# A change to a kernel

A Trainium2 kernel in raw Bass. Each change is traced through the code before it is run; then its result is given, and at the end why.

## The inputs

From the reference program:

~~~python
D_MODEL = 1024
BATCH = 1
SEQ = 256
DEPTH = 2
CHUNK = 64
N_LEFT_CHUNKS = 8
BAND = (N_LEFT_CHUNKS + 1) * CHUNK
HEAD_DIM = 64
N_HEADS_A = 8
N_HEADS_B = 8
A_W = N_HEADS_A * HEAD_DIM
B_W = N_HEADS_B * HEAD_DIM
MIX_W = A_W + B_W
REL_CLIP = 256
Q_BLOCK = 128
LRU_WIDTH = D_MODEL
LRU_BLOCKS = 4
LRU_BLOCK_W = LRU_WIDTH // LRU_BLOCKS
CONV_WIDTH = 4
LRU_C = 8.0
D_FF = -(-(8 * D_MODEL) // (3 * 256)) * 256
RMS_EPS = 1e-6
N_ATTN_LAYERS = (DEPTH + 1) // 2
N_REC_LAYERS = DEPTH // 2
N_ATTN_HEADS = D_MODEL // HEAD_DIM
N_DIFF_HEADS = N_ATTN_HEADS // 4
DIL_GROUPS = ((128, 1), (512, 4), (2048, 16))
HEADS_PER_DIL = (N_ATTN_HEADS - N_DIFF_HEADS) // len(DIL_GROUPS)
N_DIL_HEADS = HEADS_PER_DIL * len(DIL_GROUPS)
DIL_WIDTH = N_DIL_HEADS * HEAD_DIM
DIFF_QK_DIM = HEAD_DIM // 2
DIFF_QK_WIDTH = N_DIFF_HEADS * 2 * DIFF_QK_DIM
DIFF_V_WIDTH = N_DIFF_HEADS * HEAD_DIM
ATTN_IN_WIDTH = 3 * DIL_WIDTH + 2 * DIFF_QK_WIDTH + DIFF_V_WIDTH
BLOCK = 128
HGRN_HEADS = 8
def setup_inputs(seed=0):
    out = dict(first_inputs(seed))
    for name, value in second_inputs(seed + 1).items():
        if name != "x":
            out[name + "_2"] = value
    return out
def setup_inputs(seed=0):
    import zlib
    import numpy as np
    out = dict(_drawn_inputs(seed))
    spreads = {}
    factors = {'rg_b_a': 8.0,
     'rg_b_i': 8.0,
     'attn_norm_2': 7.052,
     'dil_q_gain_2': 8.0,
     'dil_k_gain_2': 8.0,
     'diff_q_gain_2': 4.808,
     'diff_k_gain_2': 5.316,
     'diff_lambda_q2_2': 5.207,
     'diff_lambda_k2_2': 3.546,
     'diff_out_gain_2': 5.576,
     'ffn_norm_2': 3.454,
     'hgrn_norm_2': 4.36,
     'hgrn_lb_logits_2': 3.228,
     'hgrn_out_gain_2': 3.561,
     'moe_norm_2': 3.072}
    for name, (base, spread) in spreads.items():
        noise = np.random.default_rng([zlib.crc32(name.encode()), seed]).standard_normal(out[name].shape)
        drawn = base * np.exp(spread * noise) if base else spread * noise
        out[name] = __import__('jax').numpy.asarray(drawn.astype(out[name].dtype))
    for name, factor in factors.items():
        out[name] = (out[name] * factor).astype(out[name].dtype)
    return out
~~~

## The kernel

This version passes the check below. Parts that the changes do not touch are left out, as marked.

~~~python
from contextlib import ExitStack
import concourse.bass as bass
from concourse import mybir
P = 128
D = 1024
SEQ = 256
KT = D // P
TT = SEQ // P
HD = 64
KEYS = P + SEQ
N_HEADS_A = 8
N_HEADS_B = 8
# ... lines 13 to 43 left out
def build(nc, a, out):
    ctx = ExitStack()
    with ctx:
# ... lines 47 to 52 left out
        ring = sb("ring", [P, NS, SLOT])
# ... lines 54 to 58 left out
        ps = ctx.enter_context(nc.psum_tensor("ps", [P, 8, 512], F32))
        def page(i, n=1):
            if i >= 8:
                flat = ring[:, NS_EARLY:NS, :].rearrange("p s n -> p (s n)")
                return flat[:, (i - 8) * 2048:(i - 8 + n) * 2048]
            return arena[:, i:i + n, :].rearrange("p s n -> p (s n)")
        def page_r(i):
            return arena_r[i][:, :] if i < 8 else ring_r[NS_EARLY + (i - 8) // 2][i % 2][:, :]
        X = page(0).rearrange("p (t d) -> p t d", t=TT)
        HT = page(1).rearrange("p (k t) -> p k t", k=KT)
        XN = page(2).rearrange("p (t d) -> p t d", t=TT)
# ... lines 70 to 74 left out
        ones128 = sb("ones128", [P, P])
        ones64 = sb("ones64", [P, P])
        ones32 = sb("ones32", [P, P])
        before = sb("before", [P, P])
# ... lines 79 to 86 left out
        epscol = sb("epscol", [P, 2])
# ... lines 88 to 271 left out
        def norm_scalar(act, k):
            for t in range(TT):
# ... lines 274 to 277 left out
                nc.scalar.activation(XN[:, t, :], X[:, t, :], ACT.Square,
# ... lines 279 to 340 left out
        def unit_scalar(act, plan, j, nbanks, dst, func=ACT.Copy, scale=1.0):
            u = plan[j][5]
            act.wait_ge(s_unit, u + 1)
            nc.scalar.activation(dst, ps[:, j % nbanks, :], func, scale=scale).then_inc(s_evac, 1)
# ... lines 345 to 354 left out
        def postnorm_scalar(act, m):
            for t in range(TT):
                act.wait_ge(s_y, 2 * m + t + 1)
                nc.scalar.activation(XN[:, 1, :] if t else junk[:, :], Y[:, t, :], ACT.Square,
# ... lines 359 to 379 left out
        silu = page(4)[:, 0:1024].rearrange("p (f t) -> p f t", f=4)
        whole = page(4)[:, 1024:2048].rearrange("p (f t) -> p f t", f=4)
# ... lines 382 to 578 left out
        def setup_gpsimd_first(pool, step):
            step.link(nc.gpsimd.memset(halves[:, :], -0.5))
            nc.gpsimd.memset(epscol[:, :], EPS)
# ... lines 582 to 584 left out
        def setup_gpsimd(pool, step):
# ... lines 586 to 588 left out
            nc.gpsimd.memset(ones128[:, :], 1.0)
# ... lines 590 to 600 left out
            nc.gpsimd.affine_select(out=before[:, :], in_=ones128[:, :], compare_op=ALU.is_gt, fill=0.0, base=0,
# ... lines 602 to 666 left out
        def setup_scalar(act):
# ... lines 668 to 671 left out
            nc.scalar.activation(e24, e24, ACT.Ln, bias=1.0).then_inc(exp_par, 1)
        QK = page(3, 2).rearrange("p (f t) -> p f t", t=SEQ)
        V = page(5).rearrange("p (t d) -> p t d", t=TT)
        OT = page(6).rearrange("p (f t) -> p f t", t=SEQ)
        four = lambda pg: pg[:, 0:4 * KEYS].rearrange("p (h k) -> p h k", h=4)
        A_sc = [four(page(2)), four(page(7))]
        A_w = [four(page(10)), four(page(11))]
        A_na = four(page(8))
        A_bias = page(8, 2)[:, 0:8 * KEYS].rearrange("p (h k) -> p h k", h=8)
        A_pt = page(8, 2)[:, 8 * KEYS:10 * KEYS].rearrange("p (h k) -> p h k", h=2)
# ... lines 682 to 739 left out
        def A_scalar(act, step):
# ... lines 741 to 746 left out
            def evac(j):
# ... lines 748 to 750 left out
                else:
                    f = 2 * (j if j < 4 else j - 2)
                    unit_scalar(act, A_plan, j, 2, QK[:, f:f + 2, :], scale=HD ** -0.5 if f // 4 in (0, 2) else 1.0)
            def exps(b):
                act.wait_ge(a_mx, b + 1)
                for i in range(4):
                    for t, c in enumerate((slice(0, P), slice(P, KEYS))):
                        ins = nc.scalar.activation(A_w[b % 2][:, i, c], A_sc[b % 2][:, i, c], ACT.Exp,
                                                   bias=neg_max[:, t, 4 * b + i:4 * b + i + 1],
                                                   accum_out=sums[:, t, 4 * b + i:4 * b + i + 1])
                ins.then_inc(a_e, 1)
            def softplus(b):
                act.wait_ge(a_na, b - 1)
                step.link(nc.scalar.activation(A_na, A_na, ACT.Exp))
                nc.scalar.activation(A_na, A_na, ACT.Ln, bias=1.0).then_inc(a_ln, 1)
# ... lines 766 to 871 left out
        R_x = page(3, 2)[:, 0:KT * (TAPS + SEQ)].rearrange("p (f t) -> p f t", f=KT)
        tiles = lambda i: page(i).rearrange("p (f t) -> p f t", f=KT)
        R_xc, R_r, R_i, R_gate, R_tau, R_a, R_u, R_y = (tiles(i) for i in (5, 6, 7, 8, 9, 10, 11, 9))
        R_h = page(3).rearrange("p (f t) -> p f t", f=KT)
# ... lines 876 to 899 left out
        def R_scalar(act, step):
# ... lines 901 to 906 left out
            for j in range(KT):
                act.wait_ge(r_gates, j + 1)
                bank = ps[:, 2 + j % 2, :]
                nc.scalar.activation(R_r[:, j, :], bank[:, 0:SEQ], ACT.Sigmoid, bias=column("b_a", j))
                nc.scalar.activation(R_i[:, j, :], bank[:, SEQ:], ACT.Sigmoid, bias=column("b_i", j)).then_inc(r_sig, 1)
            act.wait_ge(r_sig, KT)
            for j in range(KT):
                ins = nc.scalar.activation(R_tau[:, j, :], R_r[:, j, :], ACT.Tanh, scale=decay_neg[:, j:j + 1])
            ins.then_inc(r_tau, 1)
            act.wait_ge(r_tau, 1)
            step.link(nc.scalar.activation(R_u, R_tau, ACT.Ln, bias=1.0))
            nc.scalar.activation(R_u, R_u, ACT.Exp, scale=-1.0).then_inc(r_inv, 1)
            for j in range(KT):
                ins = nc.scalar.activation(R_a[:, j, :], R_r[:, j, :], ACT.Exp, scale=decay_scale[:, j:j + 1])
# ... lines 921 to 923 left out
            nc.scalar.activation(R_u, R_u, ACT.Sqrt, scale=2.0).then_inc(r_mult, 1)
# ... lines 925 to 962 left out
        E_sc = [page(i)[:, 0:3 * KEYS].rearrange("p (n k) -> p n k", n=3) for i in (7, 8, 2)]
        E_pt = page(9)[:, 0:2 * KEYS].rearrange("p (n k) -> p n k", n=2)
        E_sq = page(10).rearrange("p (n k) -> p n k", k=512)
        E_rs = page(11).rearrange("p (n k) -> p n k", k=512)
# ... lines 967 to 979 left out
        def E_tensor(pe):
            norm_tensor(pe, 4)
            def sum_squares(i):
                pe.wait_ge(e_sq, i + 1)
                if i >= 2:
                    pe.wait_ge(e_rt, i - 1)
                nc.tensor.matmul(ps[:, 2 + i % 2, :], (ones32 if i in (6, 7) else ones64)[:, :], E_sq[:, i % 2, :],
                                 start=True, stop=True).then_inc(e_nn, 1)
            pe.wait_ge(const_ok, 2)
            for j in range(12):
                unit_tensor(pe, E_plan, j, 2)
                if j - 1 in E_F:
                    sum_squares(E_F.index(j - 1))
# ... lines 993 to 1039 left out
            sum_squares(8)
            pe.wait_ge(e_qn, 9)
            out_tensor(pe, E_out, OT)
        def E_scalar(act, step):
            norm_scalar(act, 4)
            def squares(i):
                if i >= 2:
                    act.wait_ge(e_nn, i - 1)
                nc.scalar.activation(E_sq[:, i % 2, :], E_rows(i).rearrange("p f t -> p (f t)"), ACT.Square).then_inc(e_sq, 1)
            def root(i):
# ... lines 1050 to 1052 left out
                nc.scalar.activation(E_rs[:, i % 2, :], ps[:, 2 + i % 2, :], ACT.Sqrt, bias=epscol[:, 0:1],
                                     scale=1.0 / (HD // 2 if i in (6, 7) else HD)).then_inc(e_rt, 1)
# ... lines 1055 to 1068 left out
            def exps(g):
                act.wait_ge(e_mx, g + 1)
                sc = E_sc[g % 3]
                for t, c in enumerate(tile_cols):
                    for m in range(1 if g < 4 else 2):
                        v = sc[:, 0:3, c] if g < 4 else sc[:, m, c]
                        k = 2 * g + m
                        ins = nc.scalar.activation(v, v, ACT.Exp, bias=neg_max[:, t, k:k + 1], accum_out=sums[:, t, k:k + 1])
                ins.then_inc(e_e, 1)
            def copies(g):
                c0, hs = heads_before(g), heads_of(g)
                for c in range(c0, c0 + len(hs) + 1):
                    if c < c0 + len(hs):
                        act.wait_ge(e_t, c + 1)
                        if c >= 2:
                            act.wait_ge(e_pv, c - 1)
                        nc.scalar.activation(E_pt[:, c % 2, :], ps[:, 6 + c % 2, 0:KEYS], ACT.Copy).then_inc(e_pt, 1)
                    if c > c0:
                        head = hs[c - 1 - c0]
                        r = slice(HD * (head % 2), HD * (head % 2) + HD)
                        act.wait_ge(e_pv, c)
                        nc.scalar.activation(OT[r, head // 2, :], ps[r, 2 + (c - 1) % 2, 0:SEQ], ACT.Copy).then_inc(e_ot, 1)
            exps(0)
            for g in range(NG):
                if g + 1 < NG:
                    exps(g + 1)
                copies(g)
            act.wait_ge(e_ot, 16)
            squares(8)
            root(8)
            act.wait_ge(e_qn, 9)
            first_split_scalar(act, FFN[2])
        def E_vector(dve, step):
            norm_vector(dve, 4)
            def normalise(i):
                dve.wait_ge(e_rt, i + 1)
                step.link(nc.vector.reciprocal(E_rs[:, i % 2, :], E_rs[:, i % 2, :]))
                v = E_rows(i).rearrange("p f t -> p (f t)")
                nc.vector.scalar_tensor_tensor(v, v, E_gain[i], E_rs[:, i % 2, :], ALU.mult, ALU.mult).then_inc(e_qn, 1)
            for i in range(8):
                normalise(i)
            dve.wait_ge(const_ok, 2)
            def biased(g):
                sc = E_sc[g % 3]
                if g >= 3:
                    dve.wait_ge(e_t, heads_before(g - 2))
                for n in range(maps_of(g)):
                    c = maps_before(g) + n
                    head, d = (g + 4 * n, n) if g < 4 else (8 + g, 3)
                    dve.wait_ge(e_s, c + 1)
                    nc.vector.scalar_tensor_tensor(sc[:, n, :], dist[:, d, :], -slope_of(head), ps[:, 4 + c % 2, 0:KEYS],
                                                   ALU.mult, ALU.add).then_inc(e_sc, 1)
                dve.wait_ge(e_sc, maps_before(g + 1))
                for t, c in enumerate(tile_cols):
                    if g < 4:
                        ins = nc.vector.tensor_reduce(neg_max[:, t, 2 * g:2 * g + 1], sc[:, :, c], AX.XY, ALU.max, negate=True)
                    else:
                        ins = nc.vector.tensor_reduce(neg_max[:, t, 2 * g:2 * g + 2], sc[:, 0:2, c], AX.X, ALU.max, negate=True)
                ins.then_inc(e_mx, 1)
            def normalised(g):
                sc = E_sc[g % 3]
                dve.wait_ge(e_e, g + 1)
                k = 2 * g
                if g < 4:
                    step.link(nc.vector.reciprocal(sums[:, :, k:k + 1], sums[:, :, k:k + 1]))
                    for t, c in enumerate(tile_cols):
                        ins = nc.vector.tensor_scalar(sc[:, :, c], sc[:, :, c], sums[:, t, k:k + 1], None, ALU.mult)
                else:
                    step.link(nc.vector.reciprocal(sums[:, :, k:k + 2], sums[:, :, k:k + 2]))
                    step.link(nc.vector.tensor_scalar(sums[:, :, k + 1:k + 2], sums[:, :, k + 1:k + 2], neg_lam, None, ALU.mult))
                    for t, c in enumerate(tile_cols):
                        ins = nc.vector.tensor_scalar(sc[:, 0, c], sc[:, 0, c], sums[:, t, k:k + 1], None, ALU.mult)
                    step.link(ins)
                    for t, c in enumerate(tile_cols):
                        ins = nc.vector.scalar_tensor_tensor(sc[:, 0, c], sc[:, 1, c], sums[:, t, k + 1:k + 2], sc[:, 0, c],
                                                             ALU.mult, ALU.add)
                ins.then_inc(e_pn, 1)
            biased(0)
            biased(1)
            for g in range(NG):
                normalised(g)
                if g + 2 < NG:
                    biased(g + 2)
            normalise(8)
            first_split_vector(dve, FFN[2])
            residual_vector(dve, 4)
        G_q, G_k, G_b, G_g, G_o = (tiles(i) for i in (3, 4, 5, 7, 8))
        G_v = page(6).rearrange("p (t d) -> p t d", t=TT)
        G_ls, G_mx, G_ad = (page(i).rearrange("p (u n) -> p u n", u=4) for i in (9, 10, 11))
        G_pr = page(9, 2).rearrange("p (r n t) -> p r n t", r=4, n=4)
        G_e = page(11).rearrange("p (r n t) -> p r n t", r=2, n=4)
        G_tmp = page(2)
        G_st = G_tmp[:, 0:2 * 3 * P].rearrange("p (r c v) -> p r c v", r=2, c=3)
        G_ks = G_tmp[:, 768:768 + 2 * SEQ].rearrange("p (r t k) -> p r t k", r=2, t=TT)
        G_dec = G_tmp[:, 1280:1280 + HG * 4].rearrange("p (h c) -> p h c", h=HG)
        g_na, g_ln, g_kk, g_k, g_b, g_d, g_ex, g_pr, g_t, g_ks, g_s, g_at, g_kv, g_st, g_o, g_oc, g_sq, g_nn, g_rt, g_y = (
            sem("g_" + n) for n in ("na", "ln", "kk", "k", "b", "d", "ex", "pr", "t", "ks", "s", "at", "kv", "st", "o",
                                    "oc", "sq", "nn", "rt", "y"))
        G_evac = lambda j: G_plan[j][5] + 1
        def G_tensor(pe):
            norm_tensor(pe, 6)
            for j in range(13):
                unit_tensor(pe, G_plan, j, 4)
            def scores(h):
                pe.wait_ge(g_pr, h + 1)
                if h >= 1:
                    pe.wait_ge(g_ks, h)
                for t in range(TT):
                    mm = nc.tensor.transpose(ps[:, 5, t * P:(t + 1) * P], G_pr[:, h % 4, 3, t * P:(t + 1) * P], ident[:, :])
                mm.then_inc(g_t, 1)
                if h >= 1:
                    pe.wait_ge(g_at, h)
                for t in range(TT):
                    for q in range(4):
                        c0 = t * P + q // 2 * CHUNK
                        first = q % 2 * 32
                        mm = nc.tensor.matmul(ps[32 * q:32 * q + 32, 4, t * CHUNK + first:(t + 1) * CHUNK],
                                              G_pr[:, h % 4, 1, c0 + first:c0 + first + 32],
                                              G_pr[:, h % 4, 0, c0 + first:c0 + CHUNK], start=True, stop=True)
                mm.then_inc(g_s, 1)
            def states(h):
                pe.wait_ge(g_ks, h + 1)
                if h >= 1:
                    pe.wait_ge(g_st, h)
                else:
                    pe.wait_ge(s_evac, G_evac(12))
                for c in range(3):
                    r = slice(c % 2 * CHUNK, c % 2 * CHUNK + CHUNK)
                    mm = nc.tensor.matmul(ps[:, c % 2 * -6 + 6, c * P:(c + 1) * P], G_ks[r, h % 2, c // 2, :],
                                          G_v[r, c // 2, h * P:(h + 1) * P], start=True, stop=True)
                mm.then_inc(g_kv, 1)
            def outputs(h):
                pe.wait_ge(g_at, h + 1)
                if h >= 1:
                    pe.wait_ge(g_oc, h)
                for t in range(TT):
                    nc.tensor.matmul(ps[:, 7, t * P:(t + 1) * P], G_v[:, t, h * P:(h + 1) * P], scores_T[:, h % 2, t, :],
                                     start=(t == 0), stop=False, skip_group_check=True)
                pe.wait_ge(g_st, h + 1)
                for c in range(1, 4):
                    mm = nc.tensor.matmul(ps[:, 7, c * CHUNK:(c + 1) * CHUNK], G_st[:, h % 2, c - 1, :],
# ... lines 1210 to 1215 stand in the diff
                if h < 3:
                    unit_tensor(pe, G_plan, 13 + h, 4)
                states(h)
# ... lines 1219 to 1227 stand in the diff
            norm_scalar(act, 6)
            for u in range(4):
                unit_scalar(act, G_plan, u, 4, G_b[:, 2 * u:2 * u + 2, :])
                act.wait_ge(g_na, u + 1)
                step.link(nc.scalar.activation(G_ls[:, u, :], G_ls[:, u, :], ACT.Exp))
                nc.scalar.activation(G_ls[:, u, :], G_ls[:, u, :], ACT.Ln, bias=1.0).then_inc(g_ln, 1)
                act.wait_ge(g_kk, u + 1)
                step.link(nc.scalar.activation(G_ad[:, u, :], G_ad[:, u, :], ACT.Exp))
                nc.scalar.activation(G_ad[:, u, :], G_ad[:, u, :], ACT.Ln, bias=1.0)
                for f in (2 * u, 2 * u + 1):
                    ins = nc.scalar.activation(G_k[:, f, :], G_ls[:, u, (f % 2) * SEQ:(f % 2 + 1) * SEQ], ACT.Exp,
                                               bias=ln_1lb[:, f:f + 1])
                ins.then_inc(g_k, 1)
            for u in range(4):
                unit_scalar(act, G_plan, 4 + u, 4, G_q[:, 2 * u:2 * u + 2, :], ACT.Silu)
            def exps(h):
                act.wait_ge(g_d, h + 1)
                if h >= 2:
                    act.wait_ge(g_pr, h - 1)
                e = G_e[:, h % 2]
                nc.scalar.activation(e[:, 1], e[:, 0], ACT.Exp, scale=-1.0)
                nc.scalar.activation(e[:, 3], G_b[:, h, :], ACT.Exp)
                step.link(nc.scalar.activation(e[:, 2], e[:, 2], ACT.Exp))
                nc.scalar.activation(e[:, 0], e[:, 0], ACT.Exp).then_inc(g_ex, 1)
            def keys(h):
                act.wait_ge(g_t, h + 1)
                if h >= 2:
                    act.wait_ge(g_kv, h - 1)
                nc.scalar.activation(G_ks[:, h % 2], ps[:, 5, 0:SEQ].rearrange("p (t k) -> p t k", t=TT), ACT.Copy)\
                    .then_inc(g_ks, 1)
            def output(h):
                act.wait_ge(g_o, h + 1)
                nc.scalar.activation(G_o[:, h, :], ps[:, 7, 0:SEQ], ACT.Copy).then_inc(g_oc, 1)
            for i in range(4):
                unit_scalar(act, G_plan, 8 + i, 4, G_v[:, i % 2, i // 2 * 512:(i // 2 + 1) * 512])
                exps(i)
            gate = lambda u: unit_scalar(act, G_plan, 12 + u, 4, G_g[:, 2 * u:2 * u + 2, :], ACT.Sigmoid)
            gate(0)
            keys(0)
            for h in range(HG):
                if h < 3:
                    gate(h + 1)
                if h + 4 < HG:
                    exps(h + 4)
# ... lines 1272 to 1284 stand in the diff
        def G_vector(dve, step):
            norm_vector(dve, 6)
            for u in range(4):
                f2 = G_b[:, 2 * u:2 * u + 2, :].rearrange("p f t -> p (f t)")
                ls, mx, ad = G_ls[:, u, :], G_mx[:, u, :], G_ad[:, u, :]
                dve.wait_ge(s_evac, G_evac(u))
                nc.vector.scalar_tensor_tensor(ls, f2, -1.0, f2, ALU.mult, ALU.min).then_inc(g_na, 1)
                dve.wait_ge(g_ln, u + 1)
                step.link(nc.vector.scalar_tensor_tensor(ls, f2, 0.0, ls, ALU.min, ALU.subtract))
                for f in (2 * u, 2 * u + 1):
                    c = slice(f % 2 * SEQ, (f % 2 + 1) * SEQ)
                    nc.vector.tensor_scalar(mx[:, c], ls[:, c], ln_1lb[:, f:f + 1], ln_lb[:, f:f + 1], ALU.add, ALU.max)
                    ins = nc.vector.tensor_scalar(ad[:, c], ls[:, c], ln_dif[:, f:f + 1], None, ALU.add)
                step.link(ins)
                step.link(nc.vector.scalar_tensor_tensor(ad, ad, -1.0, ad, ALU.mult, ALU.min))
                nc.vector.tensor_tensor(ls, ls, f2, ALU.subtract).then_inc(g_kk, 1)
                dve.wait_ge(g_k, u + 1)
                step.link(nc.vector.tensor_tensor(mx, mx, ad, ALU.add))
                for f in (2 * u, 2 * u + 1):
                    ins = nc.vector.tensor_tensor_scan(G_b[:, f, :], restart[:, :], mx[:, f % 2 * SEQ:(f % 2 + 1) * SEQ], 0.0,
                                                       ALU.mult, ALU.add)
                ins.then_inc(g_b, 1)
            chunks = lambda v: v.rearrange("p (c t) -> p c t", t=CHUNK)
            def exponents(h):
                dve.wait_ge(g_b, h // 2 + 1)
                if h >= 2:
                    dve.wait_ge(g_pr, h - 1)
                b, e = chunks(G_b[:, h, :]), G_e[:, h % 2]
                if h < 2:
                    dve.wait_ge(g_b, 4)
                nc.vector.tensor_tensor(chunks(e[:, 0]), b, b[:, :, CHUNK // 2:CHUNK // 2 + 1].to_broadcast([P, 4, CHUNK]),
                                        ALU.subtract)
                nc.vector.tensor_tensor(chunks(e[:, 2]), b[:, :, CHUNK - 1:CHUNK].to_broadcast([P, 4, CHUNK]), b,
                                        ALU.subtract).then_inc(g_d, 1)
            def products(h):
                dve.wait_ge(g_ex, h + 1)
                dve.wait_ge(s_evac, G_evac(4 + h // 2))
                if h >= 4:
                    dve.wait_ge(g_o, h - 3)
                e, pr = G_e[:, h % 2], G_pr[:, h % 4]
                nc.vector.tensor_copy(G_dec[:, h, :], chunks(e[:, 3])[:, :, CHUNK - 1])
                for n, (x, y) in enumerate(((G_q, 0), (G_k, 1), (G_q, 3), (G_k, 2))):
                    ins = nc.vector.tensor_tensor(pr[:, n], x[:, h, :], e[:, y], ALU.mult)
                ins.then_inc(g_pr, 1)
            def seen(h):
                dve.wait_ge(g_s, h + 1)
                if h >= 2:
                    dve.wait_ge(g_o, h - 1)
                for q in range(4):
                    r, first = slice(32 * q, 32 * q + 32), q % 2 * 32
                    c0 = q // 2 * CHUNK
                    ins = nc.vector.copy_predicated(scores_T[r, h % 2, :, c0 + first:c0 + CHUNK],
                                                    causal[r, :, first:CHUNK].bitcast(I32),
                                                    ps[r, 4, 0:P].rearrange("p (t c) -> p t c", t=TT)[:, :, first:CHUNK])
                ins.then_inc(g_at, 1)
            def states(h):
                dve.wait_ge(g_kv, h + 1)
                st = G_st[:, h % 2]
                step.link(nc.vector.tensor_copy(st[:, 0], ps[:, 6, 0:P]))
                step.link(nc.vector.scalar_tensor_tensor(st[:, 1], st[:, 0], G_dec[:, h, 1:2], ps[:, 0, P:2 * P],
                                                         ALU.mult, ALU.add))
                nc.vector.scalar_tensor_tensor(st[:, 2], st[:, 1], G_dec[:, h, 2:3], ps[:, 6, 2 * P:3 * P],
                                               ALU.mult, ALU.add).then_inc(g_st, 1)
            exponents(0)
            for h in range(4):
                if h < 3:
                    exponents(h + 1)
                products(h)
            for h in range(HG):
                if h + 4 < HG:
                    exponents(h + 4)
                seen(h)
                states(h)
                if h + 4 < HG:
                    products(h + 4)
            for u in range(4):
                o = G_o[:, 2 * u:2 * u + 2, :].rearrange("p f t -> p (f t)")
                dve.wait_ge(g_rt, u + 1)
                step.link(nc.vector.scalar_tensor_tensor(o, o, column("hgrn_out_gain"), G_ad[:, u, :], ALU.mult, ALU.mult))
                dve.wait_ge(s_evac, G_evac(12 + u))
# ... lines 1365 to 1372 left out
        M_sg = page(3)[:, 0:1024].rearrange("p (r n) -> p r n", r=2)
        M_h = page(3)[:, 1024:2048].rearrange("p (r n) -> p r n", r=2)
        M_hT = page_r(4).rearrange("p (r v f j) -> p r v f j", r=2, v=2, f=4)
        M_y = page(5)[:, 0:D]
        M_v = page(5)[:, D:2 * D].rearrange("p (k j) -> p k j", k=KT)
        M_sel = page(6)[:, 0:TT * CAP].rearrange("p (t j) -> p t j", t=TT)
        M_selg = page(6)[:, 256:256 + TT * CAP].rearrange("p (t j) -> p t j", t=TT)
        M_selT = page(6)[:, 512:512 + SEQ]
# ... lines 1381 to 1418 left out
        def M_tensor(pe):
# ... lines 1420 to 1428 left out
            nc.tensor.matmul(ps[:, 5, NE:2 * NE], ones128[:, :], MASK[:, 0, :], start=True, stop=False)
            nc.tensor.matmul(ps[:, 5, NE:2 * NE], before[:, :], MASK[:, 1, :], start=False, stop=True)
            for t in range(TT):
                mm = nc.tensor.matmul(ps[:, 5, 2 * NE:3 * NE], ones128[:, :], MASK[:, t, :], start=(t == 0), stop=(t == TT - 1))
# ... lines 1433 to 1549 left out
        def M_vector(dve, step):
# ... lines 1551 to 1586 left out
            def select(e, b):
                for v, scale in ((M_selg, True), (M_sel, False)):
                    for t in range(TT):
                        ins = nc.vector.tensor_scalar(v[:, t, :], iota_j[:, bass.ds(b * CAP, CAP)] if not isinstance(b, int) else
                                                      iota_j[:, b * CAP:(b + 1) * CAP],
                                                      POS[:, t, bass.ds(e, 1)], GATE[:, t, bass.ds(e, 1)] if scale else None,
                                                      ALU.is_equal, *((ALU.mult,) if scale else ()))
# ... lines 1594 to 1715 left out
        def _(pool):
            step = Steps(pool, pool_step)
            bias = a["attn_rel_bias"]
# ... lines 1719 to 1722 left out
            pool.dma_start(A_bias, bass.AP(tensor=bias.tensor, offset=1,
# ... lines 1724 to 1782 left out
~~~

## The check

Each version is built for the chip and then run in the instruction-level simulator with its race detector on. The run must end, and the outputs must be finite and agree with the reference within bounds. A version can fail by a data race, a semaphore race, a deadlock, NaN or inf, wrong values, a read of memory that it has not written, or a refusal by the build. The simulator fills memory that was never written with NaN and refuses most reads of bytes that still belong to an earlier tile.

## Change 1, to the kernel above

~~~diff
--- before.py
+++ after.py
@@ -1210,6 +1210,9 @@
                                           G_pr[:, h % 4, 2, c * CHUNK:(c + 1) * CHUNK], start=False, stop=(c == 3),
                                           skip_group_check=True)
                 mm.then_inc(g_o, 1)
+            def sum_squares(u):
+                pe.wait_ge(g_sq, u + 1)
+                nc.tensor.matmul(ps[:, (u + 1) % 4, :], ones128[:, :], G_ls[:, u, :], start=True, stop=True).then_inc(g_nn, 1)
             pe.wait_ge(s_evac, G_evac(11))
             scores(0)
             for h in range(HG):
@@ -1219,9 +1222,9 @@
                 if h + 1 < HG:
                     scores(h + 1)
                 outputs(h)
-            for u in range(4):
-                pe.wait_ge(g_sq, u + 1)
-                nc.tensor.matmul(ps[:, u, :], ones128[:, :], G_ls[:, u, :], start=True, stop=True).then_inc(g_nn, 1)
+                if h >= 2 and h % 2 == 0:
+                    sum_squares(h // 2 - 1)
+            sum_squares(3)
             pe.wait_ge(g_y, 4)
             out_tensor(pe, G_out, G_o)
         def G_scalar(act, step):
@@ -1272,13 +1275,14 @@
                 if h + 1 < HG:
                     keys(h + 1)
                 output(h)
-            for u in range(4):
-                act.wait_ge(g_oc, 2 * u + 2)
-                nc.scalar.activation(G_ls[:, u, :], G_o[:, 2 * u:2 * u + 2, :].rearrange("p f t -> p (f t)"), ACT.Square)\
-                    .then_inc(g_sq, 1)
+                if h % 2:
+                    u = h // 2
+                    act.wait_ge(g_oc, 2 * u + 2)
+                    nc.scalar.activation(G_ls[:, u, :], G_o[:, 2 * u:2 * u + 2, :].rearrange("p f t -> p (f t)"), ACT.Square)\
+                        .then_inc(g_sq, 1)
             for u in range(4):
                 act.wait_ge(g_nn, u + 1)
-                ins = nc.scalar.activation(G_ad[:, u, :], ps[:, u, :], ACT.Ln, bias=epscol[:, 0:1], scale=1.0 / P)
+                ins = nc.scalar.activation(G_ad[:, u, :], ps[:, (u + 1) % 4, :], ACT.Ln, bias=epscol[:, 0:1], scale=1.0 / P)
             step.link(ins)
             for u in range(4):
                 nc.scalar.activation(G_ad[:, u, :], G_ad[:, u, :], ACT.Exp, scale=-0.5).then_inc(g_rt, 1)
~~~

### Trace

1. The hunks, in order.
- PE, new `sum_squares(u)`: waits `g_sq >= u+1`, multiplies `ones128` by `G_ls[:, u, :]` into PSUM bank `(u+1) % 4`, increments `g_nn`.
- PE loop: the tail loop over four u goes. `sum_squares(h//2-1)` runs at h = 2, 4, 6 after `outputs(h)`, and `sum_squares(3)` runs after the loop. Banks were u and are now 1, 2, 3, 0.
- ACT loop: the Square of u moves from the tail to the end of trips h = 1, 3, 5, 7, with u = h//2. It reads `G_o`, writes `G_ls[:, u, :]`, increments `g_sq`.
- ACT tail: the Ln reads bank `(u+1) % 4` into `G_ad`.

2. PSUM banks. `states` writes banks 6, 0, 6 (`c % 2 * -6 + 6`), so bank 0 is busy through h = 7, while banks 1 to 3 hold units 13, 14, 15 if `unit_tensor` uses j % 4 as `unit_scalar` does.
Gates 1 to 3 evacuate those units on ACT in trips 0, 1, 2. `sum_squares(0)`, in bank 1, waits for `g_sq >= 1`, whose Square follows gate(1) and gate(2) on ACT. u = 1 and u = 2 come later still.
`sum_squares(3)`, in bank 0, follows `outputs(7)`, which waits `g_st >= 8`, so DVE has finished its bank 0 read. The Ln operands use the same formula. The banks close.

3. Does a wait form a cycle? PE at h = 2 waits `g_sq >= 1`, from ACT trip 1. That trip needs `keys(2)`, hence `g_t >= 3` from `scores(2)` in PE trip 1, and `output(1)`, hence `g_o >= 2` from PE trip 1.
At h = 4, `g_sq >= 2` needs `keys(4)` (`scores(4)`, PE trip 3) and `output(3)` (PE trip 3). At h = 6 the pattern repeats with `scores(6)` and `outputs(5)`. After the loop, `g_sq >= 4` needs `outputs(7)`. No cycle appears. The `g_sq` and `g_nn` counts each remain four increments from one engine in order of u.

4. Where does `G_ls` lie once the Square is early? `G_ls` is page 9 as four rows of 512. `G_pr = page(9, 2)` is four slots of 4 x 256 = 1024 columns, from the same first column.
So `G_ls[:, 0]`, columns 0 to 511, is `G_pr` slot 0, n = 0 and 1. `G_ls[:, 1]`, columns 512 to 1023, is slot 0, n = 2 and 3. `G_ls[:, 2]` and `G_ls[:, 3]` are slot 1. Formerly the Squares came after ACT's `output(7)`, when every slot was finished with. Now slot 0 has a second owner, head 4 (4 % 4 = 0).

5. u = 0 at ACT trip 1. DVE trip 0 ends with `products(4)`, which writes slot 0, n = 0 to 3. Is the Square ordered after it? The Square follows `output(1)`, which waits `g_o >= 2`. `outputs(1)` waits `g_at >= 2`, and `seen(1)` follows `products(4)` on DVE, a strict FIFO queue in the Trainium skill. This write pair is therefore ordered through that chain.
PE reads head 4's n = 0 and n = 1 in `scores(4)` at trip 3. Its first wait pair is `g_pr >= 5` and `g_ks >= 4`. The latter comes from `keys(3)` in ACT trip 2, after the Square. So the read comes after the overwrite: `scores(4)` multiplies squares of heads 0 and 1 in place of head 4's q and k products. That gives finite wrong scores on this order.

6. u = 1 at ACT trip 3. The Square writes columns 512 to 1023, slot 0, n = 2 and 3. The n = 3 part of head 4 is read by the transposes of `scores(4)`, before `outputs(3)` on PE, and ACT waited `g_o >= 4`, so that read is finished.
Of the n = 2 part, columns 512 to 767, columns 576 to 767 are read by `outputs(4)` in `G_pr[:, h % 4, 2, c * CHUNK:(c + 1) * CHUNK]`, at PE trip 4.

7. Does anything order that read with the Square? One direction: the Square waits only `g_oc >= 4`, and ACT had waited `g_o >= 4`, which reaches `outputs(3)` and not `outputs(4)`. `outputs(4)` would bring `g_o` to 5.
Other direction: `outputs(4)` waits `g_at >= 5`, `g_oc >= 4` and `g_st >= 5`. `g_oc` reaches 4 with `output(3)`, the instruction before the Square. `g_st >= 5` comes from DVE `states(4)`, which needs `g_kv >= 5`, which needs `g_ks >= 5` from `keys(4)`, issued in ACT trip 3 before `output(3)`.
`g_at >= 5` needs `g_s >= 5` from `scores(4)`, and DVE's preceding `products(7)` needs `g_ex >= 8`, from `exps(7)` earlier in ACT trip 3. `scores(5)` needs `g_pr >= 6`, `g_ks >= 5` and `g_at >= 5`, none later. `sum_squares(1)` waits `g_sq >= 2`, but it stands after `outputs(4)`.
So no chain runs from the Square's completion to the read, or from the read to the Square. ACT writes and PE reads the same columns, 576 to 767, unordered.

8. u = 2 at trip 5 writes slot 1, n = 0 and 1. Head 5's scores were read in PE trip 4, before `outputs(5)`, and ACT waited `g_o >= 6`. u = 3 at trip 7 writes slot 1, n = 2 and 3, after `g_o >= 8` and so after `outputs(5)`. No later head takes slot 1. Both close.

9. `G_o` operand: each Square waits `g_oc >= 2u+2`, which its own engine's `output(2u+1)` supplies, so both rows are written. `G_o` is page 8, apart from `G_ls`. The operands are the same kinds as before, an SBUF matmul pair into one bank of 512 fp32 and an SBUF Square. Nothing there is illegal.

10. Forecast. Two faults share one cause, `G_ls` overlaying live `G_pr` slot 0. The overwrite of head 4's n = 0 and 1 damages values, which shows only in the comparison at the end. The second Square against `outputs(4)` has no ordering on any schedule, and the detector meets it during the run. The race is expected to be the first failure.

Verdict before the run: it fails with a data race (chance of passing: 2 in 100).

### Result

The version failed with a data race.

~~~text
RaceCondition: Single-core race (core 0)
READ(ring) without proper synchronization with prior op WRITE(ring) which is Activation instruction #561, but this READ is only synchronized with Activation instructions through #560.
Prior Instruction I-1853 : ACT Activation wait:S[g_oc]>=4 out=[dt.float32@ring_set+23040:[[28672, 128], [1, 512]]] in=[dt.float32@ring_set+20992:[[28672, 128], [1, 512]], 0, 1, 0] func=ActivationFunctionType.Square  update:S[g_sq]++1
Current Instruction I-7250 :  PE Matmult wait:S[g_st]>=5 out=[dt.float32@ps_set+3648:[[4096, 128], [1, 64]]] in=[dt.float32@ring_set+23104:[[28672, 128], [1, 64]], dt.float32@arena_set+4096:[[16384, 128], [1, 128]]] start_tensor_calc=False stop_tensor_calc=False tile_size=(128, 128) tile_position=(0, 0) 
~~~

## Trying a fix

Step 7 found it: the Square waiting `g_oc>=4` writes 512 columns from 23040, and the `g_st>=5` matmul reads 64 from 23104. Step 5's overwrite shares the cause. Squares need columns already dead; `G_q` rows 2u and 2u+1 qualify.

~~~diff
--- before.py
+++ after.py
@@ -1213,5 +1213,6 @@
             def sum_squares(u):
                 pe.wait_ge(g_sq, u + 1)
-                nc.tensor.matmul(ps[:, (u + 1) % 4, :], ones128[:, :], G_ls[:, u, :], start=True, stop=True).then_inc(g_nn, 1)
+                nc.tensor.matmul(ps[:, (u + 1) % 4, :], ones128[:, :], G_q[:, 2 * u:2 * u + 2, :].rearrange("p f t -> p (f t)"),
+                                 start=True, stop=True).then_inc(g_nn, 1)
             pe.wait_ge(s_evac, G_evac(11))
             scores(0)
@@ -1279,5 +1280,6 @@
                     u = h // 2
                     act.wait_ge(g_oc, 2 * u + 2)
-                    nc.scalar.activation(G_ls[:, u, :], G_o[:, 2 * u:2 * u + 2, :].rearrange("p f t -> p (f t)"), ACT.Square)\
+                    nc.scalar.activation(G_q[:, 2 * u:2 * u + 2, :].rearrange("p f t -> p (f t)"),
+                                         G_o[:, 2 * u:2 * u + 2, :].rearrange("p f t -> p (f t)"), ACT.Square)\
                         .then_inc(g_sq, 1)
             for u in range(4):
~~~

Only `products(2u)` and `products(2u+1)` read those `G_q` rows in the printed code. `output(2u+1)` waits for `outputs(2u+1)`, which follows `scores(2u+1)` and its wait `g_pr >= 2u+2`, so both reads precede the Square. `G_pr` stays untouched, and no count, bank or allocation changes. The remaining risk is a left-out line using page 3 before the four sums are done; `M_sg` and `M_h` there likely come later. A pass is expected. Chance of passing: 92 in 100.

The patched version passed the check.

The run confirms, in the simulator, that squares written to `G_q` rows 2u and 2u+1 meet no race and give values within bounds; the patched version was not run on a chip. The patch cures the fault: the squares and three of the four sums stay in the loop, as change 1 placed them, and no wait is added. It gives up only `G_q` values already used. By the printed code `G_k` rows, with the same last readers, offer another place (not run). The forecast's "likely come later" guesses at left-out lines.

## Why change 1 failed

The rule: a compute write moved earlier must be ordered, by waits or explicit drains already there or added, after the last read of the data that any view still holds in its bytes. It applies here because `G_ls` and `G_pr` are both views of page 9. Before change 1 the Squares followed `output(7)`, hence `g_o >= 8`, when no head needed a slot.

A wait alone does not save the u = 0 Square: it was ordered after `products(4)` and before `scores(4)`, so it needed other bytes or a later time.

A chip would be harmed: the ordered overwrite spoils head 4's scores, and the Trainium skill's big-picture page calls unsynchronised access to the same memory a real hazard (not run).

The trace in hindsight. The forecast was right. Step 7 decided it: it traced the waits that it named ahead of `outputs(4)` back to ACT work no later than `output(3)`, and the message names the same pair. The second fault, step 5's overwrite before `scores(4)`, is gone from the patched version, since its Square writes page 3; that its values would fail the comparison is not run. Step 2 rested on the left-out `unit_tensor`, marked by its own "if". The patched version keeps the same banks and waits, so for the simulator its pass settles that doubt and bears out step 3, that the waits form no cycle.

To carry over. When compute work is moved from after a loop into it, list every view of the scratch page it writes, and for each reader of data that an overlapping view still holds in those bytes find the order, by a chain of waits or an explicit drain, that holds the moved write until that read is done; where the order instead puts the write between the owner's write and that read, the reader gets the wrong values, so give the write other bytes or a later time.
